# A change to a kernel

A Trainium2 kernel in Tile for eight cores. Each change is traced through the code before it is run; then its result is given, and at the end why.

## The inputs

From the reference program:

~~~python
D_MODEL = 1024
BATCH = 1
SEQ = 512
DEPTH = 1
N_HEADS = 8
HEAD_DIM = 64
ATT_WIDTH = N_HEADS * HEAD_DIM
LRU_WIDTH = 1024
LRU_BLOCKS = 8
LRU_BLOCK_DIM = LRU_WIDTH // LRU_BLOCKS
LRU_C = 8.0
CONV_WIDTH = 4
IN_PROJ = 3 * ATT_WIDTH + 2 * LRU_WIDTH
PL_DIM = 256
N_EXPERTS = 32
TOP_K = 4
D_EXPERT = 1024
SWIGLU_LIMIT = 7.0
SWIGLU_ALPHA = 1.702
Q_BLOCK = 128
MOE_BLOCK = 128
EPS = 1e-6
kernel_name = "hybrid_stickbreak_rglru_moe_block"
~~~

The reference program's inputs, by name, type and shape, before any split over the cores:

~~~text
x: bfloat16 [1, 512, 1024]
p: bfloat16 [1, 1, 512, 256]
norm_mix_g: bfloat16 [1, 1024]
w_in: bfloat16 [1, 1024, 3584]
conv_w: bfloat16 [1, 4, 1024]
conv_b: bfloat16 [1, 1024]
lru_wa: bfloat16 [1, 8, 128, 128]
lru_ba: bfloat16 [1, 1024]
lru_wx: bfloat16 [1, 8, 128, 128]
lru_bx: bfloat16 [1, 1024]
lru_lambda: bfloat16 [1, 1024]
w_att_out: bfloat16 [1, 512, 1024]
w_lru_out: bfloat16 [1, 1024, 1024]
w_merge: bfloat16 [1, 1024, 2048]
b_merge: bfloat16 [1, 2048]
w_out: bfloat16 [1, 1024, 1024]
norm_moe_g: bfloat16 [1, 1024]
w_router: bfloat16 [1, 1024, 32]
b_router: bfloat16 [1, 32]
w_gate_up: bfloat16 [1, 32, 1024, 2048]
b_gate_up: bfloat16 [1, 32, 2048]
w_down: bfloat16 [1, 32, 1024, 1024]
b_down: bfloat16 [1, 32, 1024]
norm_pl_g: bfloat16 [1, 1024]
w_pl_gate: bfloat16 [1, 1024, 1024]
b_pl_gate: bfloat16 [1, 1024]
w_pl_proj: bfloat16 [1, 256, 1024]
norm_pl_post_g: bfloat16 [1, 1024]
norm_final_g: bfloat16 [1024]
~~~

## The kernel

This version passes the check below.

~~~python
import contextlib
import concourse.bass as bass
import concourse.tile as tile
from concourse import mybir
ALL = ("core_a", "core_b", "hbm")
F16 = mybir.dt.float16
F32 = mybir.dt.float32
I32 = mybir.dt.int32
BF = mybir.dt.bfloat16
ACT = mybir.ActivationFunctionType
ALU = mybir.AluOpType
ENG = mybir.EngineType
P = 128
S = 512
D = 1024
CAP = 128
EPS = 1e-6
GROUPS = [list(range(8))]
NW = 11
def input_shard_spec():
    return {
        "conv_w": (None, None, ALL),
        "conv_b": (None, ALL),
        "lru_wa": (None, ALL, None, None),
        "lru_ba": (None, ALL),
        "lru_wx": (None, ALL, None, None),
        "lru_bx": (None, ALL),
        "lru_lambda": (None, ALL),
        "w_out": (None, ALL, None),
        "w_gate_up": (None, ALL, None, None),
        "b_gate_up": (None, ALL, None),
        "w_down": (None, ALL, None, None),
        "b_down": (None, ALL, None),
        "p": (None, None, ALL, None),
    }
def kernel(tc: tile.TileContext, ins: dict, outs: list) -> None:
    nc = tc.nc
    pid = nc.partition_id()
    ins = {k: h[tuple(slice(None) for _ in h.shape)] for k, h in ins.items()}
    outs = [h[tuple(slice(None) for _ in h.shape)] for h in outs]
    v, a, g, t = nc.vector, nc.scalar, nc.gpsimd, nc.tensor
    def all_gather(out_ap, in_ap, pattern, sizes=None):
        with tc.collective(replica_groups=GROUPS, shared_outs=[out_ap], sems=1) as cc:
            (recv,) = cc.sems
            inc = cc.remote_dma_broadcast_einops(out_ap, in_ap, remote_sem=recv, repeat=pattern, sizes=sizes)
            cc.wait_inc(recv, inc, acquire=[out_ap])
    def token_reduce_scatter(out, src, produce, parts):
        w = 4 // parts
        for i in range(parts):
            produce(range(w * i, w * i + w))
            o, x = out[16 * w * i:16 * w * (i + 1), :], src[:, w * i:w * i + w, :]
            with tc.collective(replica_groups=GROUPS, shared_outs=[o], shared_ins=[x], sems=1) as cc:
                inc = cc.remote_dma_broadcast_einops(o, x, remote_sem=cc.sems[0], reduce="R (S p) n f -> S (n p) f", op=ALU.add, sizes={"n": w})
                cc.wait_inc(cc.sems[0], inc, acquire=[o], acquire_for_writing=[x])
    with contextlib.ExitStack() as stack:
        const = stack.enter_context(tc.sbuf_pool(name="const", bufs=1))
        wexp = stack.enter_context(tc.sbuf_pool(name="wexp", bufs=1))
        ps = stack.enter_context(tc.psum_pool(name="ps", bufs=1))
        late = stack.enter_context(tc.sbuf_pool(name="late", bufs=1))
        pre_cm = tc.sbuf_pool(name="pre", bufs=1)
        pre = pre_cm.__enter__()
        def bank(dt=F32):
            return ps.tile([P, 2048 // mybir.dt.size(dt)], dt, tag="bank", bufs=8, name="bank")
        def warm(rhs, lhsT, n):
            o = bank()
            for _ in range(n):
                t.matmul(o[0:lhsT.shape[1], :], lhsT, rhs, start=True, stop=True)
        def after(*prior):
            st = contextlib.ExitStack()
            for p in prior:
                st.enter_context(tc.issue_after(p.ins))
            return st
        def act_tables(name, *prior):
            with after(*prior):
                return a.preload_act_table_set(name)
        chunks = [0]
        def chunk(shape=(P, 8, 512), dt=BF, name="w"):
            if name == "w":
                chunks[0] += 1
            if name.startswith("x") or NW < chunks[0] <= NW + 3:
                w = wexp.tile(list(shape), dt, tag="w3", bufs=3, name=name)
                return w
            return wexp.tile(list(shape), dt, tag="w", bufs=NW, name=name)
        xt = chunk((P, 4, D), BF, "xt")
        xr = ins["x"][0].rearrange("(n p) f -> p n f", p=P)
        for n in range(4):
            nc.sync.dma_start(out=xt[:, n, :], in_=xr[:, n, :])
        xs = chunk((P, 4, D), F16, "xs")
        xT = chunk((P, 8, S), F16, "xT")
        vr1 = pre.tile([18, P], BF, name="vr1")
        vr2 = pre.tile([112, P], BF, name="vr2")
        nc.sync.dma_start(out=vr1[0:8, :], in_=ins["norm_mix_g"][0].rearrange("(r c) -> r c", c=P))
        nc.scalar.dma_start(out=vr1[8:12, :], in_=ins["conv_w"][0])
        nc.scalar.dma_start(out=vr1[12:13, :], in_=ins["conv_b"])
        nc.scalar.dma_start(out=vr1[13:14, :], in_=ins["lru_ba"])
        bm = ins["b_merge"].rearrange("o (t r c) -> (o t) r c", t=2, c=P)
        nc.gpsimd.dma_start(out=vr1[14:15, :], in_=ins["lru_bx"])
        nc.gpsimd.dma_start(out=vr1[15:16, :], in_=ins["lru_lambda"])
        nc.gpsimd.dma_start(out=vr1[16:18, :], in_=bm[:, bass.ds(pid, 1), :].rearrange("t r c -> t (r c)"))
        ident = const.tile([P, P], F16, name="ident")
        identb = const.tile([P, P], BF, name="identb")
        ones = const.tile([P, P], F16, name="ones")
        negones = const.tile([P, P], F16, name="negones")
        negtri = const.tile([P, P], F16, name="negtri")
        trist = const.tile([P, P], F16, name="trist")
        iota1 = const.tile([P, CAP], F16, name="iota1")
        iota_f = const.tile([P, CAP], F32, name="iota_f")
        kc = const.tile([P, 4], F32, name="kc")
        g.memset(ones[:], 1.0)
        g.memset(kc[:, 0:1], -0.5)
        g.memset(kc[:, 1:2], 1e-18)
        g.affine_select(out=ident[:], in_=ones[:], compare_op=ALU.is_equal, fill=0.0, base=0, pattern=[[-1, P]], channel_multiplier=1)
        v.tensor_copy(identb[:], ident[:])
        mhalf = kc[:, 0:1]
        zt = const.tile([P, 512], F16, name="zt")
        v.memset(zt[:], 0.0)
        warm(zt[:], zt[:, 0:P], 15)
        win = ins["w_in"][0].rearrange("(k p) c -> p k c", p=P)
        wmg = ins["w_merge"][0].rearrange("(k p) c -> p k c", p=P)
        Wu = pre.tile([P, 8, P], BF, name="Wu")
        Wqk = pre.tile([P, 8, P], BF, name="Wqk")
        Wv = pre.tile([P, 8, 64], BF, name="Wv")
        Wg = pre.tile([P, 8, P], BF, name="Wg")
        Wma = pre.tile([P, 8, P], BF, name="Wma")
        Wml = pre.tile([P, 8, P], BF, name="Wml")
        Wa = pre.tile([P, P], BF, name="Wa")
        Wx = pre.tile([P, P], BF, name="Wx")
        Wao = pre.tile([P, 4, P], BF, name="Wao")
        Wlo = pre.tile([P, 8, P], BF, name="Wlo")
        Wo = pre.tile([P, D], BF, name="Wo")
        nc.sync.dma_start(out=Wu[:], in_=win[:, :, bass.ds(pid * 128 + 1536, 128)])
        nc.sync.dma_start(out=Wqk[:, :, 0:64], in_=win[:, :, bass.ds(pid * 64, 64)])
        nc.sync.dma_start(out=Wqk[:, :, 64:128], in_=win[:, :, bass.ds(pid * 64 + 512, 64)])
        nc.sync.dma_start(out=Wa[:], in_=ins["lru_wa"][0, 0])
        nc.sync.dma_start(out=Wx[:], in_=ins["lru_wx"][0, 0])
        nc.sync.dma_start(out=Wg[:], in_=win[:, :, bass.ds(pid * 128 + 2560, 128)])
        nc.sync.dma_start(out=Wv[:], in_=win[:, :, bass.ds(pid * 64 + 1024, 64)])
        nc.sync.dma_start(out=Wma[:], in_=wmg[:, :, bass.ds(pid * 128, 128)])
        nc.sync.dma_start(out=Wml[:], in_=wmg[:, :, bass.ds(pid * 128 + 1024, 128)])
        V = late.tile([P, 130], F32, name="V")
        vps = bank(BF)
        t.transpose(vps[:, 0:18], vr1[:], identb[0:18, 0:18])
        v.tensor_copy(V[:, 0:18], vps[:, 0:18])
        HB = late.tile([P, 4], F32, name="HB")
        v.tensor_scalar(HB[:, 0:2], V[:, 13:15], 0.5, None, ALU.mult)
        v.tensor_scalar(HB[:, 2:4], V[:, 16:18], 0.5, None, ALU.mult)
        ssq = pre.tile([P, 4], F32, name="ssq")
        rst = pre.tile([P, 4], F32, name="rst")
        tps = [bank(F16) for _ in range(4)]
        for n in range(4):
            if n % 2:
                a.activation(xs[:, n, :], xt[:, n, :], ACT.Square, accum_out=ssq[:, n:n + 1])
            else:
                v.scalar_tensor_tensor(xs[:, n, :], xt[:, n, :], 1.0, xt[:, n, :], ALU.mult, ALU.mult, accum_out=ssq[:, n:n + 1])
            v.tensor_scalar(rst[:, n:n + 1], ssq[:, n:n + 1], 1.0 / D, EPS, ALU.mult, ALU.add)
            lastpow = g.tensor_tensor(rst[:, n:n + 1], rst[:, n:n + 1], mhalf, ALU.pow)
            v.tensor_scalar(xs[:, n, :], xt[:, n, :], rst[:, n:n + 1], None, ALU.mult)
            for k in range(8):
                t.transpose(tps[k // 2][:, (k % 2) * 512 + n * P:(k % 2) * 512 + (n + 1) * P], xs[:, n, k * P:(k + 1) * P], ident[:])
        c2 = late.tile([P, 2], F32, name="c2")
        a.activation(c2[:, 1:2], V[:, 15:16], ACT.Softplus, scale=-1.0)
        v.tensor_scalar(c2[:, 0:1], c2[:, 1:2], 4.0, None, ALU.mult)
        v.tensor_scalar(c2[:, 1:2], c2[:, 1:2], -4.0, None, ALU.mult)
        for k in range(8):
            src = tps[k // 2][:, (k % 2) * 512:(k % 2) * 512 + 512]
            if k % 2:
                a.activation(xT[:, k, :], src, ACT.Copy, scale=V[:, k:k + 1])
            else:
                v.tensor_scalar(xT[:, k, :], src, V[:, k:k + 1], None, ALU.mult)
        wao = ins["w_att_out"][0].rearrange("(R m p) c -> R p m c", R=8, p=16)
        wlo = ins["w_lru_out"][0].rearrange("(R m p) c -> R p m c", R=8, p=16)
        xown = late.tile([64, D], BF, name="xown")
        wr = late.tile([P, 8, 32], BF, name="wr")
        brt = late.tile([64, 32], BF, name="brt")
        bpg = late.tile([1, D], BF, name="bpg")
        pt = late.tile([64, 256], BF, name="pt")
        gfin = late.tile([64, D], BF, name="gfin")
        plg = late.tile([64, D], F16, name="plg")
        fs = late.tile([64, 12], F32, name="fs")
        with tc.issue_after(lastpow.ins):
            for m in range(8):
                nc.gpsimd.dma_start(out=Wlo[:, m, :], in_=wlo[:, :, m, bass.ds(pid * 128, 128)])
            for m in range(4):
                nc.gpsimd.dma_start(out=Wao[:, m, :], in_=wao[:, :, m, bass.ds(pid * 128, 128)])
        g.memset(negones[:], -1.0)
        g.affine_select(out=negtri[:], in_=negones[:], compare_op=ALU.is_ge, fill=0.0, base=0, pattern=[[-1, P]], channel_multiplier=1)
        g.affine_select(out=trist[:], in_=ones[:], compare_op=ALU.is_gt, fill=0.0, base=0, pattern=[[1, P]], channel_multiplier=-1)
        g.iota(iota_f[:], pattern=[[1, CAP]], base=1, channel_multiplier=0, allow_small_or_imprecise_dtypes=True)
        g.tensor_copy(iota1[:], iota_f[:])
        nc.sync.dma_start(out=Wo[:], in_=ins["w_out"][0])
        gt = late.tile([P, 8, CAP], F16, name="gt")
        ut = late.tile([P, 8, CAP], F16, name="ut")
        yTs = [late.tile([P, 8, CAP], F16, name=f"yT{i}") for i in range(2)]
        for w in (gt, ut, *yTs):
            g.memset(w[:], 0.0)
        own = pre.tile([64, 3 * S], F16, name="own")
        gat = late.tile([P, 4, 3 * S], F16, name="gat", tag="gat")
        e2r = late.tile([64, D], F16, name="e2r")
        pay = late.tile([64, 1056], F16, name="pay")
        X = late.tile([P, 4, 3 * S], F16, name="X", tag="gat")
        Wgu = {}
        Wdn = {}
        held = {}
        def load_half(h):
            n, u = h // 2, h % 2
            e, part = n // 6, n % 6
            if u == 0:
                held[n] = chunk()
            w = held[n]
            k = slice(4 * u, 4 * u + 4)
            if 9 <= h < 32:
                dep = own[0:1, 2 * S - 1:3 * S:S] if h < 15 else (e2[0:1, 3, 511:1023:511] if h < 20 else pay[0:1, 1054:1056])
                g.tensor_copy(w[0:1, 0, u * 256:u * 256 + 2] if part < 4 else w[0:1, 4 * u, 0:2], dep)
            if part < 4:
                src = ins["w_gate_up"][0, e].rearrange("(k p) (u c) -> p k u c", p=P, u=2)[:, :, u, part * 256:(part + 1) * 256]
                nc.sync.dma_start(out=w[:, :, u * 256:(u + 1) * 256], in_=src)
                Wgu[e, part] = w
            else:
                hf = part - 4
                src = ins["w_down"][0, e].rearrange("(k p) c -> p k c", p=P)[:, k, hf * 512:(hf + 1) * 512]
                nc.sync.dma_start(out=w[:, k, :], in_=src)
                Wdn[e, hf] = w
        for h in range(6):
            load_half(h)
        nc.sync.dma_start(out=vr2[0:8, :], in_=ins["norm_moe_g"][0].rearrange("(r c) -> r c", c=P))
        nc.sync.dma_start(out=vr2[8:16, :], in_=ins["norm_pl_g"][0].rearrange("(r c) -> r c", c=P))
        nc.sync.dma_start(out=vr2[80:112, :], in_=ins["b_down"][0].rearrange("e (j c) -> (e j) c", c=P))
        nc.sync.dma_start(out=vr2[16:80, :], in_=ins["b_gate_up"][0].rearrange("e (j c) -> (e j) c", c=P))
        nc.sync.dma_start(out=xown[:], in_=ins["x"][0, bass.ds(pid * 64, 64), :])
        nc.sync.dma_start(out=wr[:], in_=ins["w_router"][0].rearrange("(k p) e -> p k e", p=P))
        nc.sync.dma_start(out=brt[:], in_=ins["b_router"].to_broadcast([64, 32]))
        nc.sync.dma_start(out=bpg[:], in_=ins["b_pl_gate"])
        nc.sync.dma_start(out=pt[:], in_=ins["p"][0, 0])
        nc.sync.dma_start(out=gfin[:], in_=ins["norm_final_g"].unsqueeze(0).to_broadcast([64, D]))
        for h in range(6, 9):
            load_half(h)
        def load_rest(lo, hi):
            for h in range(lo, hi):
                load_half(h)
        def proj(W):
            o = bank()
            for k in range(8):
                t.matmul(o[:], W[:, k, :], xT[:, k, :], start=(k == 0), stop=(k == 7))
            return o
        pu = proj(Wu)
        uc = pre.tile([P, S], F32, name="uc", tag="uca2")
        uch = pre.tile([P, S], F16, name="uch")
        v.tensor_scalar(uc[:], pu[:], V[:, 11:12], V[:, 12:13], ALU.mult, ALU.add)
        for j in range(2):
            sft = 3 - j
            v.scalar_tensor_tensor(uc[:, sft:S], pu[:, 0:S - sft], V[:, 8 + j:9 + j], uc[:, sft:S], ALU.mult, ALU.add)
        v.scalar_tensor_tensor(uch[:, 1:S], pu[:, 0:S - 1], V[:, 10:11], uc[:, 1:S], ALU.mult, ALU.add)
        v.tensor_copy(uch[:, 0:1], uc[:, 0:1])
        pqk = proj(Wqk)
        qT = pre.tile([64, S], F16, name="qT")
        kT = pre.tile([64, S], F16, name="kT")
        a.activation(qT[:], pqk[0:64, :], ACT.Copy, scale=0.125)
        a.copy(kT[:], pqk[64:128, :])
        sps = []
        for b in range(4):
            w = S - b * P
            pz = bank()
            t.matmul(pz[:, 0:w], kT[:, b * P:(b + 1) * P], qT[:, b * P:S], start=True, stop=True)
            sp = pre.tile([P, w], F16, name=f"sp{b}")
            last_sp = a.activation(sp[:], pz[:, 0:w], ACT.Softplus)
            v.tensor_tensor(sp[:, 0:P], sp[:, 0:P], trist[:], ALU.mult)
            sps.append(sp)
        prr = bank()
        t.matmul(prr[:], Wa[:], uch[:], start=True, stop=True)
        pii = bank()
        t.matmul(pii[:], Wx[:], uch[:], start=True, stop=True)
        pg = proj(Wg)
        tr = pre.tile([P, S], F32, name="tr")
        ti = pre.tile([P, S], F16, name="ti")
        tT = pre.tile([P, S], F32, name="tT")
        gl = pre.tile([P, S], F16, name="gl")
        at = pre.tile([P, S], F32, name="at")
        a2 = pre.tile([P, S], F32, name="a2", tag="uca2")
        hs = tr
        pre1 = act_tables("gelu_apprx_tanh_and_others", last_sp)
        with after(pre1):
            th = [a.activation(tr[:], prr[:], ACT.Tanh, bias=HB[:, 0:1], scale=0.5),
                  a.activation(tT[:], tr[:], ACT.Tanh, bias=c2[:, 0:1], scale=c2[:, 0:1]),
                  a.activation(ti[:], pii[:], ACT.Tanh, bias=HB[:, 1:2], scale=0.5),
                  a.activation(gl[:], pg[:], ACT.Gelu_apprx_tanh)]
        pre2 = act_tables("natural_log_exp_and_others", *th)
        with after(pre2):
            a.activation(at[:], tr[:], ACT.Exp, bias=c2[:, 1:2], scale=c2[:, 1:2])
        bt = pre.tile([P, S], F16, name="bt")
        rt_ = tT
        v.scalar_tensor_tensor(bt[:], ti[:], 1.0, uch[:], ALU.add, ALU.mult)
        v.tensor_tensor(a2[:], at[:], at[:], ALU.mult)
        v.scalar_tensor_tensor(a2[:], a2[:], 1.0, tT[:], ALU.add, ALU.mult)
        with after(pre2):
            a.activation(rt_[:], a2[:], ACT.Ln, bias=kc[:, 1:2])
            lexp = [a.activation(rt_[:], rt_[:], ACT.Exp, scale=-0.5)]
        v.tensor_tensor(a2[:], a2[:], rt_[:], ALU.mult)
        v.tensor_tensor(hs[:], a2[:], rt_[:], ALU.mult)
        v.tensor_tensor(a2[:], a2[:], bt[:], ALU.mult)
        v.scalar_tensor_tensor(a2[:], hs[:], 3.0, a2[:], ALU.subtract, ALU.mult)
        v.tensor_tensor_scan(hs[:], at[:], a2[:], 0.0, ALU.mult, ALU.add)
        for hf in range(2):
            v.tensor_tensor(own[:, hf * S:(hf + 1) * S], hs[hf * 64:(hf + 1) * 64, :], gl[hf * 64:(hf + 1) * 64, :], ALU.mult)
        pv = bank()
        for n in range(4):
            for k in range(8):
                t.matmul(pv[:, n * 64:(n + 1) * 64], xT[:, k, n * P:(n + 1) * P], Wv[:, k, :], start=(k == 0), stop=(k == 7))
        vv = pre.tile([P, 4, 64], F16, name="vv")
        v.tensor_copy(vv[:].rearrange("p a b -> p (a b)"), pv[:, 0:256])
        pat = bank()
        for b in range(4):
            w = S - b * P
            pw = bank()
            t.matmul(pw[:, 0:w], kT[:, b * P:(b + 1) * P], qT[:, b * P:S], start=True, stop=False)
            for c in range(b, 4):
                t.matmul(pw[:, (c - b) * P:w], (negtri if c == b else negones)[:], sps[c][:], start=False, stop=(c == 3))
            ww = pre.tile([P, S], F16, name="ww", tag="ww", bufs=2)
            with after(pre2):
                lexp.append(a.activation(ww[:, 0:w], pw[:, 0:w], ACT.Exp))
            v.tensor_tensor(ww[:, 0:P], ww[:, 0:P], trist[:], ALU.mult)
            t.matmul(pat[0:64, b * P:S], vv[:, b, :], ww[:, 0:w], start=(b == 0), stop=(b == 3))
        v.tensor_copy(own[:, 2 * S:3 * S], pat[0:64, :])
        pma = proj(Wma)
        pml = proj(Wml)
        ta = pre.tile([P, S], F16, name="ta")
        tl = pre.tile([P, S], F16, name="tl")
        pre3 = act_tables("exp_and_others", *lexp)
        with after(pre3):
            a.activation(ta[:], pma[:], ACT.Tanh, bias=HB[:, 2:3], scale=0.5)
            a.activation(tl[:], pml[:], ACT.Tanh, bias=HB[:, 3:4], scale=0.5)
        all_gather(gat[:], own[:], "R (n p) f -> S (R p) n f", sizes={"n": 4})
        load_rest(9, 15)
        warm(sps[0][:], trist[:], 16)
        v.tensor_scalar(tl[:], tl[:], -0.25, -0.25, ALU.mult, ALU.add)
        py = bank()
        for n in range(4):
            t.matmul(py[:], Wao[:, n, :], gat[:, n, 2 * S:3 * S], start=(n == 0), stop=(n == 3))
        m1 = uch
        m2 = bt
        mg = pre.tile([P, 4, 8, 16], F16, name="mg")
        v.scalar_tensor_tensor(m1[:], ta[:], 1.0, py[:], ALU.add, ALU.mult)
        py2 = bank()
        for hf in range(2):
            for n in range(4):
                t.matmul(py2[:], Wlo[:, hf * 4 + n, :], gat[:, n, hf * S:(hf + 1) * S], start=(hf + n == 0), stop=(hf + n == 4))
        v.tensor_tensor(m2[:], tl[:], py2[:], ALU.mult)
        v.tensor_tensor(mg[:], m1[:].rearrange("p (s n q) -> p n s q", s=8, n=4), m2[:].rearrange("p (s n q) -> p n s q", s=8, n=4), ALU.add)
        e2 = late.tile([P, 4, 3 * S], F16, name="e2", tag="gat")
        def out_proj(tiles):
            for n in tiles:
                for hf in range(2):
                    o = bank()
                    t.matmul(o[:], mg[:, n].rearrange("p s q -> p (s q)"), Wo[:, hf * 512:(hf + 1) * 512], start=True, stop=True)
                    if hf:
                        v.tensor_scalar(e2[:, n, hf * 512:(hf + 1) * 512], o[:], 0.5, None, ALU.mult)
                    else:
                        a.activation(e2[:, n, hf * 512:(hf + 1) * 512], o[:], ACT.Copy, scale=0.5)
        token_reduce_scatter(e2r, e2[:, :, 0:D], out_proj, 1)
        load_rest(15, 20)
        vps2 = bank(BF)
        t.transpose(vps2[:, 0:112], vr2[:], identb[0:112, 0:112])
        v.tensor_copy(V[:, 18:130], vps2[:, 0:112])
        wrg = late.tile([P, 8, 32], F16, name="wrg")
        v.tensor_tensor(wrg[:], wr[:], V[:, 18:26].unsqueeze(2).to_broadcast([P, 8, 32]), ALU.mult)
        h1 = late.tile([64, D], F32, name="h1")
        sc = late.tile([64, 8], F32, name="sc")
        jk = late.tile([64, D], F16, name="jk")
        for hf in range(2):
            c = slice(hf * 512, hf * 512 + 512)
            v.tensor_tensor(h1[:, c], xown[:, c], e2r[:, c], ALU.add)
            a.activation(jk[:, c], h1[:, c], ACT.Square, scale=1.0 / 32, accum_out=sc[:, hf:hf + 1])
        v.tensor_scalar(sc[:, 2:3], sc[:, 0:1], sc[:, 1:2], EPS, ALU.add, ALU.add)
        g.tensor_tensor(sc[:, 3:4], sc[:, 2:3], mhalf[0:64], ALU.pow)
        a.activation(pay[:, 0:512], h1[:, 0:512], ACT.Copy, scale=sc[:, 3:4])
        v.tensor_scalar(pay[:, 512:1024], h1[:, 512:1024], sc[:, 3:4], None, ALU.mult)
        x2T = late.tile([P, 8, 64], F16, name="x2T")
        tpx = bank(F16)
        for k in range(8):
            t.transpose(tpx[:, k * 64:(k + 1) * 64], pay[:, k * P:(k + 1) * P], ident[0:64, 0:64])
        v.tensor_copy(x2T[:].rearrange("p k q -> p (k q)"), tpx[:, 0:512])
        pl = bank()
        for k in range(8):
            t.matmul(pl[0:64, 0:32], x2T[:, k, :], wrg[:, k, :], start=(k == 0), stop=(k == 7))
        lg = late.tile([64, 32], F32, name="lg")
        m8 = late.tile([64, 8], F32, name="m8")
        ex = late.tile([64, 32], F32, name="ex")
        v.tensor_tensor(lg[:], pl[0:64, 0:32], brt[:], ALU.add)
        v.max(m8[:], lg[:])
        v.tensor_scalar(sc[:, 4:5], m8[:, 0:1], -1.0, None, ALU.mult)
        exps = a.activation(ex[:], lg[:], ACT.Exp, bias=sc[:, 4:5], scale=1.0)
        act_tables("sigmoid_and_others", exps)
        v.tensor_scalar(lg[:], lg[:], m8[:, 3:4], None, ALU.is_ge)
        v.scalar_tensor_tensor(ex[:], ex[:], 1.0, lg[:], ALU.mult, ALU.mult, accum_out=sc[:, 5:6])
        v.reciprocal(sc[:, 5:6], sc[:, 5:6])
        v.tensor_scalar(pay[:, 1024:1056], ex[:], sc[:, 5:6], None, ALU.mult)
        pre_cm.__exit__(None, None, None)
        mo = stack.enter_context(tc.sbuf_pool(name="moe", bufs=1))
        all_gather(X[:, :, 0:1056], pay[:], "R (n p) f -> S (R p) n f", sizes={"n": 4})
        load_rest(20, 48)
        warm(x2T[:].rearrange("p k q -> p (k q)"), trist[:], 13)
        Wpp = chunk()
        gpost = Wpp[0:64, 4:6, :].rearrange("p h c -> p (h c)")
        nc.sync.dma_start(out=Wpp[:, 0:4, :].rearrange("p (k h) c -> p k (h c)", h=2), in_=ins["w_pl_proj"][0].rearrange("(k p) c -> p k c", p=P))
        nc.sync.dma_start(out=gpost, in_=ins["norm_pl_post_g"].to_broadcast([64, D]))
        Wpg = []
        for hf in range(2):
            w = chunk()
            nc.sync.dma_start(out=w[:], in_=ins["w_pl_gate"][0].rearrange("(k p) c -> p k c", p=P)[:, :, hf * 512:(hf + 1) * 512])
            Wpg.append(w)
        G = mo.tile([P, 4, 4], F32, name="G")
        M = mo.tile([P, 4, 4], F16, name="M")
        v.tensor_copy(G[:], X[:, :, 1024:1056][:, :, bass.ds(pid * 4, 4)])
        v.tensor_scalar(M[:], G[:], 0.0, None, ALU.is_gt)
        pc = bank()
        for n in range(4):
            t.matmul(pc[:, 0:4], ones[:], M[:, n, :], start=(n == 0), stop=(n == 3))
        pp = bank()
        t.matmul(pp[:, 0:16], trist[:], M[:].rearrange("p n e -> p (n e)"), start=True, stop=False, skip_group_check=True)
        for n in range(3):
            for n2 in range(n + 1, 4):
                t.matmul(pp[:, n2 * 4:n2 * 4 + 4], ones[:], M[:, n, :], start=False, stop=(n == 2), skip_group_check=True)
        cnt = mo.tile([P, 4], I32, name="cnt")
        v.tensor_scalar(cnt[:], pc[:, 0:4], 16.0, float(CAP), ALU.max, ALU.min)
        pos1 = mo.tile([P, 4, 4], F32, name="pos1")
        v.scalar_tensor_tensor(pos1[:].rearrange("p n e -> p (n e)"), pp[:, 0:16], 1.0, M[:].rearrange("p n e -> p (n e)"), ALU.add, ALU.mult)
        Sel = mo.tile([P, 4, 4, CAP], BF, name="Sel")
        posh = mo.tile([P, 4, 4], F16, name="posh")
        v.tensor_copy(posh[:], pos1[:])
        SGT = mo.tile([P, 4, 4, P], F16, name="SGT")
        for e in range(4):
            v.tensor_tensor(Sel[:, :, e, :], iota1[:].unsqueeze(1).to_broadcast([P, 4, CAP]), posh[:, :, e:e + 1].to_broadcast([P, 4, CAP]), ALU.is_equal)
        rt, rv, ra = [], [], []
        def widths(e):
            val = nc.values_load(cnt[0:1, e:e + 1], engines=[ENG.PE, ENG.Activation, ENG.DVE], min_val=16, max_val=CAP,
                                 skip_runtime_bounds_check_because="clamped to [16, CAP] by the instruction that wrote it")
            for eng, lst in ((t, rt), (v, rv), (a, ra)):
                r = eng.shape_register(e)
                eng.move_shape([r], [[(1, val)]])
                lst.append(r)
        def gather(e):
            widths(e)
            xe = mo.tile([P, 8, CAP], BF, name="xe", tag="xe", bufs=4)
            for k4 in range(2):
                o = bank()
                for kk in range(4):
                    k = k4 * 4 + kk
                    for n in range(4):
                        t.matmul(o[:, kk * CAP:(kk + 1) * CAP].shape_from_register(rt[e]), X[:, n, k * P:(k + 1) * P],
                                 Sel[:, n, e, :].shape_from_register(rt[e]), start=(n == 0), stop=(n == 3))
                for kk in range(4):
                    k = k4 * 4 + kk
                    src = o[:, kk * CAP:(kk + 1) * CAP]
                    if kk % 2:
                        a.activation(xe[:, k, :].shape_from_register(ra[e]), src.shape_from_register(ra[e]), ACT.Copy, scale=V[:, 18 + k:19 + k])
                    else:
                        v.tensor_scalar(xe[:, k, :].shape_from_register(rv[e]), src.shape_from_register(rv[e]), V[:, 18 + k:19 + k], None, ALU.mult)
            return xe
        def scatter_weights(e):
            SG = mo.tile([P, 4, CAP], F16, name="SG", tag="SG", bufs=2)
            for n in range(4):
                v.tensor_scalar(SG[:, n, :], iota1[:], pos1[:, n, e:e + 1], G[:, n, e:e + 1], ALU.is_equal, ALU.mult)
            o = bank(F16)
            for n in range(4):
                t.transpose(o[:, n * P:(n + 1) * P], SG[:, n, :], ident[:])
            a.copy(SGT[:, e].rearrange("p n q -> p (n q)"), o[:, 0:512])
        def gate_up(e, xe):
            actT = mo.tile([P, 8, CAP], BF, name="actT", tag="actT", bufs=2)
            sg = mo.tile([P, 8, CAP], F16, name="sg", tag="sg", bufs=2)
            for j2 in range(4):
                W = Wgu[e, j2]
                o = bank()
                for q in range(4):
                    for k in range(8):
                        t.matmul(o[:, q * CAP:(q + 1) * CAP].shape_from_register(rt[e]), W[:, k, q * P:(q + 1) * P],
                                 xe[:, k, :].shape_from_register(rt[e]), start=(k == 0), stop=(k == 7))
                for q in range(2):
                    j = j2 * 2 + q
                    c = 34 + e * 16 + j
                    v.tensor_scalar(gt[:, j, :].shape_from_register(rv[e]), o[:, q * CAP:(q + 1) * CAP].shape_from_register(rv[e]),
                                    V[:, c:c + 1], 7.0, ALU.add, ALU.min)
                    a.activation(ut[:, j, :].shape_from_register(ra[e]), o[:, (q + 2) * CAP:(q + 3) * CAP].shape_from_register(ra[e]),
                                 ACT.Identity, bias=V[:, c + 8:c + 9])
                sl = slice(j2 * 2, j2 * 2 + 2)
                a.activation(sg[:, sl], gt[:, sl], ACT.Sigmoid, scale=1.702)
                v.tensor_scalar(ut[:, sl], ut[:, sl], 7.0, -7.0, ALU.min, ALU.max)
                v.tensor_tensor(sg[:, sl], sg[:, sl], gt[:, sl], ALU.mult)
                v.scalar_tensor_tensor(actT[:, sl], ut[:, sl], 1.0, sg[:, sl], ALU.add, ALU.mult)
            return actT
        ys = {}
        def down(e, actT):
            yT = yTs[e % 2]
            y = mo.tile([P, D], F16, name="y", tag="y", bufs=4)
            for hf in range(2):
                o = bank()
                for q in range(4):
                    for k in range(8):
                        t.matmul(o[:, q * CAP:(q + 1) * CAP].shape_from_register(rt[e]), Wdn[e, hf][:, k, q * P:(q + 1) * P],
                                 actT[:, k, :].shape_from_register(rt[e]), start=(k == 0), stop=(k == 7))
                for q in range(4):
                    d = hf * 4 + q
                    c = 98 + e * 8 + d
                    src = o[:, q * CAP:(q + 1) * CAP]
                    if q % 2:
                        a.activation(yT[:, d, :].shape_from_register(ra[e]), src.shape_from_register(ra[e]), ACT.Identity, bias=V[:, c:c + 1])
                    else:
                        v.tensor_scalar(yT[:, d, :].shape_from_register(rv[e]), src.shape_from_register(rv[e]), V[:, c:c + 1], None, ALU.add)
            o = bank(F16)
            for d in range(8):
                t.transpose(o[:, d * P:(d + 1) * P], yT[:, d, :], ident[:])
            for hf in range(2):
                (v.tensor_copy if hf else a.copy)(y[:, hf * 512:(hf + 1) * 512], o[:, hf * 512:(hf + 1) * 512])
            ys[e] = y
        e4r = e2r
        e4 = mo.tile([P, 4, D], F16, name="e4")
        xes = [gather(0), gather(1)]
        acts = [gate_up(0, xes[0])]
        scatter_weights(0)
        xes.append(gather(2))
        acts.append(gate_up(1, xes[1]))
        down(0, acts[0])
        scatter_weights(1)
        xes.append(gather(3))
        acts.append(gate_up(2, xes[2]))
        down(1, acts[1])
        scatter_weights(2)
        scatter_weights(3)
        down(2, acts[2])
        acts.append(gate_up(3, xes[3]))
        for n in range(4):
            for hf in range(2):
                o = bank()
                for i in range(3):
                    t.matmul(o[:], SGT[:, i, n, :], ys[i][:, hf * 512:(hf + 1) * 512], start=(i == 0), stop=(i == 2))
                (v.tensor_copy if hf else a.copy)(e4[:, n, hf * 512:(hf + 1) * 512], o[:])
        down(3, acts[3])
        def combine(tiles):
            for n in tiles:
                for hf in range(2):
                    o = bank()
                    dst = e4[:, n, hf * 512:(hf + 1) * 512]
                    if not hf:
                        t.matmul(o[:], ident[:], dst, start=True, stop=False)
                    t.matmul(o[:], SGT[:, 3, n, :], ys[3][:, hf * 512:(hf + 1) * 512], start=(hf == 1), stop=True)
                    if hf:
                        v.tensor_tensor(dst, o[:], dst, ALU.add)
                    else:
                        a.copy(dst, o[:])
        gs = mo.tile([64, D], F16, name="gs")
        token_reduce_scatter(e4r, e4[:, :, 0:D], combine, 2)
        ptT = mo.tile([P, 2, 64], BF, name="ptT")
        tb = bank(BF)
        for k in range(2):
            t.transpose(tb[:, k * 64:(k + 1) * 64], pt[:, k * P:(k + 1) * P], identb[0:64, 0:64])
        v.tensor_copy(ptT[:].rearrange("p k q -> p (k q)"), tb[:, 0:128])
        plv = X[0:64, 0, 0:D]
        for hf in range(2):
            o = bank()
            c = slice(hf * 512, hf * 512 + 512)
            for k in range(2):
                t.matmul(o[0:64, :], ptT[:, k, :], Wpp[:, 2 * k + hf, :], start=(k == 0), stop=(k == 1))
            v.tensor_copy(plv[:, c], o[0:64, :])
            a.activation(gs[:, c], o[0:64, :], ACT.Square, scale=1.0 / 32, accum_out=fs[:, hf:hf + 1])
        def rstd(i):
            v.tensor_scalar(fs[:, i + 2:i + 3], fs[:, i:i + 1], fs[:, i + 1:i + 2], EPS, ALU.add, ALU.add)
            g.tensor_tensor(fs[:, i + 3:i + 4], fs[:, i + 2:i + 3], mhalf[0:64], ALU.pow)
            return fs[:, i + 3:i + 4]
        r = rstd(0)
        v.scalar_tensor_tensor(plg[:], plv, r, gpost, ALU.mult, ALU.mult)
        warm(x2T[:].rearrange("p k q -> p (k q)"), trist[:], 40)
        hn = pay
        hg = mo.tile([64, D], F32, name="hg")
        jf = jk
        ob = pay[:, 0:1024].bitcast(BF)
        hnT = mo.tile([P, 8, 64], F16, name="hnT")
        for hf in range(2):
            c = slice(hf * 512, hf * 512 + 512)
            v.tensor_tensor(h1[:, c], h1[:, c], e4r[:, c], ALU.add)
            a.activation(jf[:, c], h1[:, c], ACT.Square, scale=1.0 / 32, accum_out=fs[:, 4 + hf:5 + hf])
        r = rstd(4)
        a.activation(hn[:, 0:512], h1[:, 0:512], ACT.Copy, scale=r)
        v.tensor_scalar(hn[:, 512:1024], h1[:, 512:1024], r, None, ALU.mult)
        tb2 = bank(F16)
        for k in range(8):
            t.transpose(tb2[:, k * 64:(k + 1) * 64], hn[:, k * P:(k + 1) * P], ident[0:64, 0:64])
        v.tensor_tensor(hnT[:], tb2[:, 0:512].rearrange("p (k q) -> p k q", k=8), V[:, 26:34].unsqueeze(2).to_broadcast([P, 8, 64]), ALU.mult)
        for hf in range(2):
            c = slice(hf * 512, hf * 512 + 512)
            o = bank()
            t.matmul(o[0:64, :], ones[0:1, 0:64], bpg[0:1, c], start=True, stop=False)
            for k in range(8):
                t.matmul(o[0:64, :], hnT[:, k, :], Wpg[hf][:, k, :], start=False, stop=(k == 7))
            a.activation(gs[:, c], o[0:64, :], ACT.Sigmoid)
            v.tensor_tensor(gs[:, c], gs[:, c], plg[:, c], ALU.mult)
            v.tensor_tensor(h1[:, c], h1[:, c], gs[:, c], ALU.add)
            a.activation(jf[:, c], h1[:, c], ACT.Square, scale=1.0 / 32, accum_out=fs[:, 8 + hf:9 + hf])
        for hf in range(2):
            c = slice(hf * 512, hf * 512 + 512)
            v.tensor_tensor(hg[:, c], h1[:, c], gfin[:, c], ALU.mult)
        r = rstd(8)
        a.activation(ob[:, 0:512], hg[:, 0:512], ACT.Copy, scale=r)
        v.tensor_scalar(ob[:, 512:1024], hg[:, 512:1024], r, None, ALU.mult)
        oall = chunk((P, 4, D), BF, "oall")
        all_gather(oall[:], ob, "R (n p) f -> S (R p) n f", sizes={"n": 4})
        osrc = outs[0][0].rearrange("(R n p) f -> R p n f", R=8, n=4)
        for n in range(4):
            (nc.scalar if n % 2 else nc.sync).dma_start(out=osrc[:, :, n, :], in_=oall[:, n, :])
~~~

## The check

Each version is built for the chip and then run in the instruction-level simulator with its race detector on. The run must end, and the outputs must be finite and agree with the reference within bounds. A version can fail by a data race, a semaphore race, a deadlock, NaN or inf, wrong values, a read of memory that it has not written, or a refusal by the build. The simulator fills memory that was never written with NaN and refuses most reads of bytes that still belong to an earlier tile. Tile gives a tile its slot at its first write; tiles of one tag take their slots in the order in which the code first writes them, while other ready work may be reordered; a deadlock over slots is found when the kernel is built. The race detector takes semaphore waits and drains, with what follows from them, as order. Queue order serves between TensorE's matmuls and transposes, except in the row-tile case below; on another engine it does not order a compute instruction's write after an earlier compute instruction's read, whatever the distance. It also counts as data races, when nothing orders them, two engines on one PSUM bank and 32-partition quadrant, reads included; two matmuls from different row tiles of one tiling mode into one bank and quadrant; and two Pool instructions in which different Q7 cores both read or both write the same 16 partitions, the cores being counted from each operand's start partition. A wait on an engine's compute instruction covers its earlier compute instructions. Most reads of SBUF or PSUM bytes last written under another tensor's name are refused, padding included.

## Change 1, to the kernel above

~~~diff
--- before.py
+++ after.py
@@ -187,6 +187,7 @@
         g.affine_select(out=trist[:], in_=ones[:], compare_op=ALU.is_gt, fill=0.0, base=0, pattern=[[1, P]], channel_multiplier=-1)
         g.iota(iota_f[:], pattern=[[1, CAP]], base=1, channel_multiplier=0, allow_small_or_imprecise_dtypes=True)
         g.tensor_copy(iota1[:], iota_f[:])
+        g.memset(iota1[:, 48:], 9999.0)
         nc.sync.dma_start(out=Wo[:], in_=ins["w_out"][0])
         gt = late.tile([P, 8, CAP], F16, name="gt")
         ut = late.tile([P, 8, CAP], F16, name="ut")
@@ -420,7 +421,11 @@
             for n2 in range(n + 1, 4):
                 t.matmul(pp[:, n2 * 4:n2 * 4 + 4], ones[:], M[:, n, :], start=False, stop=(n == 2), skip_group_check=True)
         cnt = mo.tile([P, 4], I32, name="cnt")
-        v.tensor_scalar(cnt[:], pc[:, 0:4], 16.0, float(CAP), ALU.max, ALU.min)
+        v.tensor_scalar(cnt[:], pc[:, 0:4], 16.0, 48.0, ALU.max, ALU.min)
+        cmax = mo.tile([P, 1], F32, name="cmax")
+        v.tensor_reduce(cmax[:], pc[:, 0:4], mybir.AxisListType.X, ALU.max)
+        cmi = mo.tile([P, 1], I32, name="cmi")
+        v.tensor_copy(cmi[:], cmax[:])
         pos1 = mo.tile([P, 4, 4], F32, name="pos1")
         v.scalar_tensor_tensor(pos1[:].rearrange("p n e -> p (n e)"), pp[:, 0:16], 1.0, M[:].rearrange("p n e -> p (n e)"), ALU.add, ALU.mult)
         Sel = mo.tile([P, 4, 4, CAP], BF, name="Sel")
@@ -533,6 +538,54 @@
                     t.matmul(o[:], SGT[:, i, n, :], ys[i][:, hf * 512:(hf + 1) * 512], start=(i == 0), stop=(i == 2))
                 (v.tensor_copy if hf else a.copy)(e4[:, n, hf * 512:(hf + 1) * 512], o[:])
         down(3, acts[3])
+        def overflow():
+            Gp = mo.tile([P, 4, 4], F32, name="Gp")
+            v.tensor_scalar(Gp[:], pos1[:], 48.0, None, ALU.is_gt)
+            v.tensor_tensor(Gp[:], Gp[:], G[:], ALU.mult)
+            xf = chunk((P, 8, S), BF, "w_xf")
+            for k in range(8):
+                o = bank(F16)
+                for n in range(4):
+                    t.transpose(o[:, n * P:(n + 1) * P], X[:, n, k * P:(k + 1) * P], ident[:])
+                v.tensor_scalar(xf[:, k, :], o[:, 0:S], V[:, 18 + k:19 + k], None, ALU.mult)
+            af = chunk((P, 8, S), BF, "w_af")
+            sf = chunk((P, 8, S), F16, "w_sf")
+            brow = chunk((P, 8, 512), BF, "w_b")
+            wf = [chunk((P, 8, 512), BF, "w_f") for _ in range(2)]
+            for e in range(4):
+                for part in range(4):
+                    W = wf[part % 2]
+                    for u in range(2):
+                        src = ins["w_gate_up"][0, e].rearrange("(k p) (u c) -> p k u c", p=P, u=2)[:, :, u, part * 256:(part + 1) * 256]
+                        nc.sync.dma_start(out=W[:, :, u * 256:(u + 1) * 256], in_=src)
+                    for q in range(2):
+                        j = part * 2 + q
+                        c = 34 + e * 16 + j
+                        og, ou = bank(), bank()
+                        for k in range(8):
+                            t.matmul(og[:], W[:, k, q * P:(q + 1) * P], xf[:, k, :], start=(k == 0), stop=(k == 7))
+                        for k in range(8):
+                            t.matmul(ou[:], W[:, k, (q + 2) * P:(q + 3) * P], xf[:, k, :], start=(k == 0), stop=(k == 7))
+                        v.tensor_scalar(sf[:, 0, :], og[:], V[:, c:c + 1], 7.0, ALU.add, ALU.min)
+                        a.activation(sf[:, 2, :], sf[:, 0, :], ACT.Sigmoid, scale=1.702)
+                        v.tensor_scalar(sf[:, 1, :], ou[:], V[:, c + 8:c + 9], 7.0, ALU.add, ALU.min)
+                        v.tensor_scalar(sf[:, 1, :], sf[:, 1, :], -7.0, None, ALU.max)
+                        v.tensor_tensor(sf[:, 2, :], sf[:, 2, :], sf[:, 0, :], ALU.mult)
+                        v.scalar_tensor_tensor(af[:, j, :], sf[:, 1, :], 1.0, sf[:, 2, :], ALU.add, ALU.mult)
+                nc.sync.dma_start(out=brow[0:1, 0:2, :].rearrange("p h c -> p (h c)"), in_=ins["b_down"][0, e:e + 1, :])
+                for hf in range(2):
+                    W = wf[hf]
+                    nc.sync.dma_start(out=W[:], in_=ins["w_down"][0, e].rearrange("(k p) c -> p k c", p=P)[:, :, hf * 512:(hf + 1) * 512])
+                    for n in range(4):
+                        o = bank()
+                        t.matmul(o[:], ones[0:1, 0:P], brow[0:1, hf, :], start=True, stop=False)
+                        for k in range(8):
+                            t.matmul(o[:], af[:, k, n * P:(n + 1) * P], W[:, k, :], start=False, stop=(k == 7))
+                        dst = e4[:, n, hf * 512:(hf + 1) * 512]
+                        v.scalar_tensor_tensor(dst, o[:], Gp[:, n, e:e + 1], dst, ALU.mult, ALU.add)
+        over = nc.values_load(cmi[0:1, 0:1], min_val=0, max_val=S, skip_runtime_bounds_check_because="a count of at most S tokens")
+        with tc.If(over > 48):
+            overflow()
         def combine(tiles):
             for n in tiles:
                 for hf in range(2):
~~~

### Trace

1. The hunks.
 - Hunk 1: `g.memset(iota1[:, 48:], 9999.0)` rewrites columns 48..127 of `iota1` (const pool, F16) on Pool.
 - Hunk 2: the upper clamp of `cnt` falls from 128 to 48. New tiles in pool moe are `cmax` [P,1] F32, from a `tensor_reduce` of `pc` (PSUM), and `cmi` [P,1] I32.
 - Hunk 3: `overflow()` adds `Gp` (moe), six `chunk` tiles, new uses of tag `bank`, sync-queue DMAs and updates of `e4`. `over = nc.values_load(cmi[0:1, 0:1], ...)` and `tc.If(over > 48)` guard it.

2. `iota1`. `g.tensor_copy(iota1[:], iota_f[:])` writes 1..128, then the memset overwrites columns 48..127, so columns 0..47 keep 1..48. 9999 rounds to 10000 in F16. Both Pool instructions start at partition 0, so each Q7 core writes its own 16 partitions twice. Tile tracks the write after write, and readers depend on both writers. Readers are `Sel` (against `posh`) and `SG` (against `pos1`). Positions are at most 512, so 10000 never matches and slots 48..127 are all zero in both matrices.

3. Widths. `cnt` is in 16..48. `values_load` declares 16..CAP, a wider range, so its bound holds. An expert with 64 tokens gives val = 48: `gather` writes `xe[:, k, 0:48]`, and matmuls read the same width through `rt[e]`. `sg` and `actT` work on all 128 columns of `gt` and `ut`, which were memset to 0.0 before use, so the tail is zero or an earlier expert's finite values. `yT` is likewise memset, and its stale columns meet zero rows of `SGT`. NaN does not enter here.

4. Is the branch taken? 512 tokens × 4 picks / 32 experts averages 64 per expert, so the maximum of four local counts should exceed 48 on practically every core. The body must be right in itself.

5. The condition. `ones` times `M` gives each count on every partition of `pc`. `tensor_reduce` over X takes the maximum of four F32 values from one PSUM input, which VectorE may read; the copy to I32 is exact. `cmi` is fully written before `values_load` reads partition 0. With no `engines` list the printed lines do not show which engines load the value; the default is presumably all, which covers those the block uses. The positional order `AxisListType.X, ALU.max` cannot be checked from printed lines.

6. Arithmetic of the body. `Gp = (pos1 > 48) * G`: `pos1` is 1-based and zero for unselected tokens, so positions 1..48 go through the main path and 49 up through overflow; none is counted twice or lost. `xf[:, k, n*128+q]` is the transpose of `X[q, n, k*128+p]` scaled by `V[:, 18 + k]`, as `gather` does. `X` is written in columns 0..1055 and k=7 ends at 1024.

 Expert 0, part 0: `W` columns 0..255 are gate and 256..511 up; q=0 uses 0:128 and 256:384, biases c=34 and 42. Middle, e=2, part 1, q=1: j=3, c=69, up 77. Last, e=3, part 3, q=1: j=7, c=34+48+7=89, up 97, just below `b_down` at 98. Clamps follow the main path: gate min 7, up min 7 then max -7, sigmoid 1.702, (up+1)·glu.

 Down: K=1 `ones` × `brow` adds the bias with `start=True`, then eight accumulating matmuls, the last with `stop`. `dst = o*Gp + dst` holds. Does `e4` exist by then? The loop before `down(3, ...)` writes both halves of all four n; `combine` later adds only expert 3's main part. The sum is complete.

7. Operands. `og` and `ou` are 512 fp32, one bank each. DVE takes one tensor from PSUM and at most one from SBUF, all from partition 0. Sync DMAs go BF to BF, as existing weight loads do, so no cast arises. F16 `ones` with BF `brow` has both operands 16-bit, the same pairing as `ones` with `bpg`. K=1 and K=128 writes differ in tiling mode and are queue-ordered on TensorE. The transposes are 2-byte, unit step, even runs at word boundaries, and per the Trainium skill's PSUM page they land at their own addresses. Each PSUM bank is passed between PE and DVE by Tile's dependencies; in the body, ACT touches only `sf`.

8. Slots of tag `w`. The names `w_xf`, `w_af`, `w_sf`, `w_b`, `w_f` are not `"w"` and do not start with x. Could they land in `w3`? `chunks[0]` is 24 + 1 + 2 = 27, outside 12..14, so they use `w`, bufs 11. Still needed afterwards: `Wpp` and two `Wpg`, leaving 8 for 6 tiles. Even if the block were scheduled ahead of `down(3)`, its two `Wdn` tiles would make 5 held and 6 free: exactly enough. `oall` comes after them and reuses a slot once they are released. The readers that the sync loads of earlier weights wait on are all written before the branch. No slot cycle.

9. Reuse inside the body. `wf[part % 2]` is rewritten for part 2 after part 0's matmuls, then for down hf 0 and 1; `brow` is rewritten per expert; `sf` per j. Each is the same tile name, and Tile tracks write after read between DMA, PE, ACT and DVE. `brow` is read only at `[0:1, hf, :]`, which its DMA wrote.

10. Space, in bytes. const 3360; wexp 14×8192 = 114688; late 42592; moe before 50656. Sum 211296 against about 208 KiB. Additions: `Gp` 64, `cmax` 32, `cmi` 32 → 211424. That leaves about 1,400, so it fits. Pool pre is closed before moe opens.

11. After the block. `plv` overwrites `X` only after the overflow transposes read it, a tracked write after read. `combine` reads `e4` after the updates. No collective stands inside the branch, so cores with different decisions cannot mismatch in collective count. Sigmoid is in the set preloaded earlier, and the body uses no other table function.

12. Precision: F16 `e4` takes four additional roundings, small beside BF weights.

13. Weighing. No fault was found that is certain on any schedule. The riskiest new access is the read-modify-write of `e4` under `tc.If`, closed by `(v.tensor_copy if hf else a.copy)(e4[:, n, ...], o[:])` before it and by tracked order with `combine` after it. What remains open is builder behaviour: the `tensor_reduce` argument order, the default engines of `values_load`, and `wexp` tiles allocated inside the branch. A build refusal ranks first among these and a slot deadlock second. The forecast is that the version passes.

Verdict before the run: it passes the check (chance of passing: 71 in 100).

### Result

The version passed the check.

## Why change 1 passed

A near version deadlocked:

~~~text
concourse.bass_interp.DeadlockException: Deadlock detected!
Tile w_xf_2096 (needed by I-2092, BassTileConditionalBlock from kernel.py::586) is waiting for a slot of tag 'w' of pool 'wexp' (bufs=11); only 3 of that tag's slots are held (by w_724, w_727, w_729), but this control-flow block can't start until as many are free as its body uses.
If the tiles on a line above must be live at the same time, raise bufs= for their tag or give some of them another tag.
Core 0, ins I-3341, InstMatmult from kernel.py::594 deadlocked waiting for instruction I-3259, InstTensorScalarPtr from kernel.py::584 to complete in instruction I-3341
[cut]
~~~

From that version to this one:

~~~diff
--- before.py
+++ after.py
@@ -550,8 +550,10 @@
                 v.tensor_scalar(xf[:, k, :], o[:, 0:S], V[:, 18 + k:19 + k], None, ALU.mult)
             af = chunk((P, 8, S), BF, "w_af")
-            sf = chunk((P, 4, S), F16, "w_sf")
+            sf = chunk((P, 8, S), F16, "w_sf")
+            brow = chunk((P, 8, 512), BF, "w_b")
+            wf = [chunk((P, 8, 512), BF, "w_f") for _ in range(2)]
             for e in range(4):
                 for part in range(4):
-                    W = chunk((P, 8, 512), BF, "w_f")
+                    W = wf[part % 2]
                     for u in range(2):
                         src = ins["w_gate_up"][0, e].rearrange("(k p) (u c) -> p k u c", p=P, u=2)[:, :, u, part * 256:(part + 1) * 256]
@@ -571,12 +573,11 @@
                         v.tensor_tensor(sf[:, 2, :], sf[:, 2, :], sf[:, 0, :], ALU.mult)
                         v.scalar_tensor_tensor(af[:, j, :], sf[:, 1, :], 1.0, sf[:, 2, :], ALU.add, ALU.mult)
-                brow = chunk((1, D), BF, "w_b")
-                nc.sync.dma_start(out=brow[:], in_=ins["b_down"][0, e:e + 1, :])
+                nc.sync.dma_start(out=brow[0:1, 0:2, :].rearrange("p h c -> p (h c)"), in_=ins["b_down"][0, e:e + 1, :])
                 for hf in range(2):
-                    W = chunk((P, 8, 512), BF, "w_f")
+                    W = wf[hf]
                     nc.sync.dma_start(out=W[:], in_=ins["w_down"][0, e].rearrange("(k p) c -> p k c", p=P)[:, :, hf * 512:(hf + 1) * 512])
                     for n in range(4):
                         o = bank()
-                        t.matmul(o[:], ones[0:1, 0:P], brow[0:1, hf * 512:(hf + 1) * 512], start=True, stop=False)
+                        t.matmul(o[:], ones[0:1, 0:P], brow[0:1, hf, :], start=True, stop=False)
                         for k in range(8):
                             t.matmul(o[:], af[:, k, n * P:(n + 1) * P], W[:, k, :], start=False, stop=(k == 7))
~~~

The riskiest place is slot demand under `tc.If(over > 48)`. The message gives the deciding rule: a control-flow block "can't start until as many are free as its body uses".

This body makes six `chunk` tiles: `w_xf`, `w_af`, `w_sf`, `w_b` and two `w_f`. All take tag `w`, with `bufs=NW` = 11, because their names do not start with x and `chunks[0]`, 27 by then, is outside 12..14. Three slots stay held, so eight are free and six fit.

The line that keeps it right is `wf = [chunk((P, 8, 512), BF, "w_f") for _ in range(2)]`, with `W = wf[part % 2]`, `W = wf[hf]` and the hoisted `brow`.

The near version called `chunk` inside `for e in range(4)`: four gate-up, one `brow` and two down tiles per expert, or 28, plus three, which is 31. The message shows 3 of 11 slots held, by `w_724`, `w_727` and `w_729`, likely `Wpp` and the two `Wpg`. The `Wpg` readers need `hnT`, hence `e4r`, hence `combine` and the block's own `e4` updates. `Wpp` holds `gpost`, which is read together with `plv`, and `plv` overwrites `X` only after the block's transposes have read it. Those slots cannot be released first. The version that passed takes 104 tiles of tag `bank` in the same block with `bufs=8`, so the demand is presumably capped at `bufs`; capped at 11, it still exceeds eight. A deadlock over slots is found while the kernel is built, so that version was never run.

On a chip. No chip run of this version is shown, and a pass in the simulator leaves that open.

The trace in hindsight. The forecast was right. Step 8 decided it: 27 earlier `"w"` chunks, three held, eight free for six tiles, matching the message's three holders. It did not state the rule that the whole body must be admitted at once, but its count meets that rule.

Recounted, one sentence is too wide: step 7's "one tensor from PSUM and at most one from SBUF" fits only the DVE instructions that read PSUM. The products of `Gp` with `G` and of the `sf` rows take two SBUF tensors, harmlessly, since all start at partition 0. Step 10's sum is right: 211296 + 128 = 211424, leaving about 1,400.

Step 4 is an estimate about routing; the pass does not show which cores took the branch. Step 5 left the `tensor_reduce` order and the default engines open, and step 13 the allocation inside the branch. The passing build and run settle these for this version. Step 13 names `e4` as the riskiest access and ranks slots behind a build refusal, though the near version failed on slots.

To carry over. When a change puts new tiles inside a Tile `If`, count every tile that its unrolled body is the first to write, wherever it is allocated, per tag, up to that tag's `bufs`. Compare that with the slots left free by tiles whose readers come after the block, and reuse tiles made once where the loop would exceed them.
